# A change to a kernel

A Trainium2 kernel in raw Bass. Each change is traced through the code before it is run; then its result is given, and at the end why.

## The inputs

From the reference program:

~~~python
D_MODEL = 1024
BATCH = 1
SEQ = 4096
DEPTH = 1
CHUNK = 64
D_MIX = D_MODEL
D_SSM = D_MIX // 2
SSM_GROUP = 16
SSM_GROUPS = D_SSM // SSM_GROUP
SSM_STATE = 64
D_ATTN = D_MIX - D_SSM
HEAD_DIM = 64
N_Q_HEADS = D_ATTN // HEAD_DIM
N_KV_HEADS = 2
Q_PER_KV = N_Q_HEADS // N_KV_HEADS
WINDOW = 128
WINDOW_CHUNKS = WINDOW // CHUNK
NUM_BUCKETS = 32
MAX_DISTANCE = 128
RMS_EPS = 1e-6
NEG_INF = -1e30
KV_WIDTH = N_KV_HEADS * HEAD_DIM
SPLITS = (D_SSM, 2 * D_SSM, 2 * D_SSM + D_ATTN, 2 * D_SSM + D_ATTN + KV_WIDTH, 2 * D_SSM + D_ATTN + 2 * KV_WIDTH)
D_IN = 2 * D_SSM + D_ATTN + 2 * KV_WIDTH + D_ATTN
kernel_name = "hymba_s5_swa_sink_hybrid"
_drawn_inputs = setup_inputs
def setup_inputs(seed: int = 0) -> dict:
    key = jax.random.key(seed)
    ks = jax.random.split(key, 18)
    f32 = jnp.float32
    nrm = lambda k, shp, sc: jax.random.normal(k, shp, f32) * sc
    x = jax.random.normal(ks[0], (BATCH, SEQ, D_MODEL), f32)
    norm_g = 1.0 + nrm(ks[1], (DEPTH, D_MODEL), 0.02)
    w_in = nrm(ks[2], (DEPTH, D_MODEL, D_IN), D_MODEL ** -0.5)
    ssm_lambda_re = -0.5 + nrm(ks[3], (DEPTH, SSM_GROUPS, SSM_STATE), 0.01)
    ssm_lambda_im = (jnp.pi * jnp.arange(SSM_STATE, dtype=f32))[None, None, :] + nrm(ks[4], (DEPTH, SSM_GROUPS, SSM_STATE), 0.01)
    ssm_log_dt = jax.random.uniform(ks[5], (DEPTH, SSM_GROUPS), f32, math.log(1e-3), math.log(1e-1))
    ssm_b_re = nrm(ks[6], (DEPTH, SSM_GROUPS, SSM_STATE, SSM_GROUP), (2 * SSM_GROUP) ** -0.5)
    ssm_b_im = nrm(ks[7], (DEPTH, SSM_GROUPS, SSM_STATE, SSM_GROUP), (2 * SSM_GROUP) ** -0.5)
    ssm_c_re = nrm(ks[8], (DEPTH, SSM_GROUPS, SSM_GROUP, SSM_STATE), SSM_STATE ** -0.5)
    ssm_c_im = nrm(ks[9], (DEPTH, SSM_GROUPS, SSM_GROUP, SSM_STATE), SSM_STATE ** -0.5)
    ssm_d = nrm(ks[10], (DEPTH, D_SSM), 1.0)
    ssm_glu_w = nrm(ks[11], (DEPTH, D_SSM, D_SSM), D_SSM ** -0.5)
    ssm_glu_b = nrm(ks[12], (DEPTH, D_SSM), 0.01)
    attn_sinks = nrm(ks[13], (DEPTH, N_Q_HEADS), 0.5)
    rel_bias = nrm(ks[14], (NUM_BUCKETS, N_Q_HEADS), 0.1)
    w_out = nrm(ks[15], (DEPTH, D_MIX, D_MODEL), D_MIX ** -0.5)
    final_norm_g = 1.0 + nrm(ks[16], (D_MODEL,), 0.02)
    return {"x": x, "norm_g": norm_g, "w_in": w_in,
            "ssm_lambda_re": ssm_lambda_re, "ssm_lambda_im": ssm_lambda_im, "ssm_log_dt": ssm_log_dt,
            "ssm_b_re": ssm_b_re, "ssm_b_im": ssm_b_im, "ssm_c_re": ssm_c_re, "ssm_c_im": ssm_c_im,
            "ssm_d": ssm_d, "ssm_glu_w": ssm_glu_w, "ssm_glu_b": ssm_glu_b,
            "attn_sinks": attn_sinks, "rel_bias": rel_bias, "w_out": w_out, "final_norm_g": final_norm_g}
def setup_inputs(seed=0):
    import zlib
    import numpy as np
    out = dict(_drawn_inputs(seed))
    spreads = {}
    factors = {'norm_g': 8.0,
     'ssm_lambda_re': 64.0,
     'ssm_lambda_im': 32.072,
     'ssm_log_dt': 33.352,
     'ssm_b_re': 45.496,
     'ssm_b_im': 45.56,
     'ssm_c_re': 45.312,
     'ssm_c_im': 45.736,
     'ssm_glu_b': 64.0,
     'attn_sinks': 8.0,
     'rel_bias': 8.0,
     'final_norm_g': 8.198}
    for name, (base, spread) in spreads.items():
        noise = np.random.default_rng([zlib.crc32(name.encode()), seed]).standard_normal(out[name].shape)
        drawn = base * np.exp(spread * noise) if base else spread * noise
        out[name] = __import__('jax').numpy.asarray(drawn.astype(out[name].dtype))
    for name, factor in factors.items():
        out[name] = (out[name] * factor).astype(out[name].dtype)
    return out
~~~

## The kernel

This version passes the check below. Parts that the changes do not touch are left out, as marked.

~~~python
import math
from contextlib import ExitStack
import numpy as np
import concourse.bass as bass
from concourse import mybir
F32 = mybir.dt.float32
F16 = mybir.dt.float16
I32 = mybir.dt.int32
ALU = mybir.AluOpType
ACT = mybir.ActivationFunctionType
AX = mybir.AxisListType.X
ABSMAX = bass.bass_isa.ReduceOp.absmax
ds = bass.ds
P = 128
SEQ, D = 4096, 1024
KT = D // P
D_SSM, GROUP, STATE = 512, 16, 64
GROUPS = D_SSM // GROUP
HEADS, HD = 8, 64
CHUNK = 64
BUCKETS, MAX_DISTANCE = 32, 128
EPS = 1e-6
NEG_INF = -1e30
D_IN = 2304
U0, GS0, Q0, K0, V0, GA0 = 0, 512, 1024, 1536, 1664, 1792
STEP = P // GROUP
NCH = SEQ // STEP
LINE = 192
# ... lines 29 to 42 left out
class Chain:
    def __init__(self, eng, sem, base=0):
        self.eng, self.sem, self.base, self.n = eng, sem, base, 0
    def link(self, ins):
        self.n += 1
        ins.then_inc(self.sem, 1)
        self.eng.wait_ge(self.sem, self.base + self.n)
class Layer:
# ... lines 51 to 53 left out
        self.ws = d("ws", [GROUPS, P, 5 * P])
        self.lines = d("lines", [HEADS, CHUNK, LINE])
        self.u_rows = d("u_rows", [SEQ, D_SSM])
        self.q_t = d("q_t", [P, SEQ // CHUNK, 4, CHUNK])
        self.k_t = d("k_t", [P, CHUNK + SEQ])
        self.v_rows = d("v_rows", [CHUNK + SEQ, P])
        self.gs_t = d("gs_t", [4, P, SEQ])
        self.ga_t = d("ga_t", [4, P, SEQ])
        self.y_t = d("y_t", [D_SSM, STEP, NCH])
    def sb(self, ctx, name, shape, dt=F32):
        return ctx.enter_context(self.nc.sbuf_tensor(f"{self.stage}_{name}", shape, dt))
    def ps(self, ctx, name, shape, dt=F32):
        return ctx.enter_context(self.nc.psum_tensor(f"{self.stage}_{name}", shape, dt))
    def sem(self, ctx, *names):
        got = [ctx.enter_context(self.nc.semaphore(f"{self.stage}_{n}")) for n in names]
        return got if len(got) > 1 else got[0]
    def build(self):
        self.stage = "all"
        with ExitStack() as ctx:
            self.ident = self.sb(ctx, "ident", [P, P])
            self.theta_hi = self.sb(ctx, "theta_hi", [P, GROUPS])
            self.theta_lo = self.sb(ctx, "theta_lo", [P, GROUPS])
            self.rho = self.sb(ctx, "rho", [P, GROUPS])
            self.bias_all = self.sb(ctx, "bias_all", [P, 2, 4, P])
# ... lines 78 to 120 stand in the diff
            ct_done, c_ready, pw_ready, g_ready, ca_ready, bb_ready, wt_done, w_copied, w_swapped, k_done, k_copied = \
# ... lines 122 to 131 stand in the diff
                def load(dst, src, sem=loaded):
                    sp.dma_start(dst, src).then_inc(sem, 16)
                    n_loads[0] += 1
                with nc.allow_non_contiguous_dma(reason="small transposed parameters"):
                    for half in (slice(0, H2), slice(H2, P)):
# ... lines 137 to 140 left out
                    load(b0[0:H2], re)
                    load(b0[H2:P], im)
                    load(b0s[0:H2], im)
                    load(b0s[H2:P], re)
                    load(skip[:, :], i["ssm_d"][0].rearrange("(g h) -> h g", h=GROUP))
                    cre, cim = (i[n][0].rearrange("(a g) h p -> (g h) a p", a=4) for n in ("ssm_c_re", "ssm_c_im"))
# ... lines 147 to 152 stand in the diff
                sp.wait_ge(w2_ready, 1)
                sp.dma_start(self.ws[:, :, 4 * P:5 * P].rearrange("g p c -> p g c"),
                             w2[:, :, :, :].rearrange("p g l h -> p g (l h)")).then_inc(stored, 16)
                sp.wait_ge(kpad_ready, 1)
                for j in range(STEP):
# ... lines 158 to 168 stand in the diff
                nc.scalar.activation(s("dt"), s("ldt"), ACT.Exp).then_inc(dt_ready, 1)
                act.wait_ge(arg_ready, 1)
                nc.scalar.activation(s("mag"), s("decay"), ACT.Exp).then_inc(decay_ready, 1)
                act.wait_ge(reduced, 1)
                nc.scalar.activation(s("sin"), s("ang"), ACT.Sin)
# ... lines 174 to 180 stand in the diff
                tt = lambda o, a, b, op: c.link(nc.vector.tensor_tensor(o, a, b, op))
                ts = lambda o, a, x, y, op0, op1: c.link(nc.vector.tensor_scalar(o, a, x, y, op0, op1))
# ... lines 183 to 192 stand in the diff
                tt(s("phi"), s("lim"), s("dt"), M)
                nc.vector.tensor_scalar(s("turns"), s("phi"), 1.0 / TWO_PI, None, M).then_inc(arg_ready, 1)
                v.wait_ge(arg_ready, 1)
                ts(s("whole"), s("turns"), ROUND, ROUND, A, S)
                stt(s("ang"), s("whole"), -C1, s("phi"), M, A)
                stt(s("ang"), s("whole"), -C2, s("ang"), M, A)
                stt(s("ang"), s("whole"), -C3, s("ang"), M, A)
                nc.vector.tensor_scalar(s("ang"), s("ang"), 3.1415925, -3.1415925, ALU.min, ALU.max).then_inc(reduced, 1)
                v.wait_ge(reduced, 1)
# ... lines 202 to 238 left out
                nc.vector.tensor_tensor(pw[:, STEP, 1], s("a"), s("b"), A).then_inc(pw_ready, 1)
# ... lines 240 to 243 left out
                nc.vector.tensor_tensor(bb[:, :, :], bb[:, :, :], tv[:, :, :], A).then_inc(bb_ready, 1)
# ... lines 245 to 248 left out
                for j in range(STEP):
# ... lines 250 to 252 left out
                    if j < STEP - 1:
                        tt(g_in[:, :, j, :], g_in[:, :, j, :], tv[:, :, :], A)
                nc.vector.tensor_tensor(g_in[:, :, j, :], g_in[:, :, j, :], tv[:, :, :], A).then_inc(g_ready, 1)
                for l in range(STEP + 1):
                    tt(ca[:, :, l, :], c1[:, :, :], over_h(pw[:, l, 0]), M)
                    tt(tv[:, :, :], c2[:, :, :], over_h(pw[:, l, 1]), M)
                    if l < STEP:
# ... lines 260 to 281 stand in the diff
                nc.gpsimd.memset(self.ident[:, :], 0.0).then_inc(ident_set, 1)
                g.wait_ge(ident_set, 1)
                nc.gpsimd.affine_select(out=self.ident[:, :], in_=self.ident[:, :], compare_op=ALU.not_equal, fill=1.0,
                                        base=0, pattern=[[-1, P]], channel_multiplier=1).then_inc(ident_ready, 1)
                g.wait_ge(pw_ready, 1)
                for t in range(STEP):
                    c.link(nc.gpsimd.tensor_tensor(w2[:, :, t, :], c2[:, :, :], over_h(pw[:, t + 1, 0]), ALU.mult))
                    c.link(nc.gpsimd.tensor_tensor(tp[:, :, :], c1[:, :, :], over_h(pw[:, t + 1, 1]), ALU.mult))
# ... lines 290 to 295 stand in the diff
                pe.wait_ge(c_loaded, 64)
                for v in range(2):
# ... lines 298 to 303 stand in the diff
                        pe.wait_ge(w_swapped, q - 1)
                    for a in range(4):
                        last = nc.tensor.transpose(in_ps[:, q % 2, a, :],
                                                   g_in[:, 4 * q + a].rearrange("p j h -> p (j h)"), self.ident[:, :])
                    last.then_inc(wt_done, 1)
                pe.wait_ge(ca_ready, 1)
                for q in range(GROUPS // 4):
                    if q >= 2:
                        pe.wait_ge(k_copied, q - 1)
                    for a in range(4):
                        g = 4 * q + a
# ... lines 315 to 441 stand in the diff
        ACCS = 3
        seen = {"d": 0, "a": 0}
        nth = []
        for e, _, _ in order:
# ... lines 446 to 448 left out
        with ExitStack() as ctx:
# ... lines 450 to 457 left out
            stage = {e: self.sb(ctx, f"stage_{e}", [P, 2, BLK]) for e in "da"}
# ... lines 459 to 461 left out
            squares, mean_ready, rstd_ready, xs_ready, t_done, hi_ready, lo_ready, acc_done = self.sem(
                ctx, "squares", "mean_ready", "rstd_ready", "xs_ready", "t_done", "hi_ready", "lo_ready", "acc_done")
            moved = {e: self.sem(ctx, f"moved_{e}") for e in "da"}
            stored = {e: [self.sem(ctx, f"stored_{e}{n}") for n in range(2)] for e in "da"}
            x_rows = i["x"][0].rearrange("(t p) d -> t p d", p=P)
            def load_x(sp, T, par):
                sp.wait_ge(xs_ready, T + 1)
                sp.dma_start(x_in[:, par, :], x_rows[ds(T, 1)].rearrange("a p d -> p (a d)")).then_inc(x_loaded[par], 16)
# ... lines 470 to 472 left out
            def dve_mean(v, T, par):
                v.wait_ge(squares, T + 1)
                nc.vector.tensor_scalar(stat[:, par, 1:2], stat[:, par, 0:1], 1.0 / D / X_SCALE ** 2, EPS / X_SCALE ** 2,
                                        ALU.mult, ALU.add).then_inc(mean_ready, 1)
# ... lines 477 to 483 left out
            def pe_transposes(pe, T, par):
                pe.wait_ge(xs_ready, T + 3)
                pe.wait_ge(lo_ready, T + 1)
                for k in range(KT):
                    last = nc.tensor.transpose(t_ps[:, par, k, :], xs[:, par, k * P:(k + 1) * P], self.ident[:, :])
                last.then_inc(t_done, 1)
            def act_hi(act, T, par, t, bp):
                act.wait_ge(t_done, T + 3)
                nc.scalar.copy(x_hi[:, bp, :, t * P:(t + 1) * P], t_ps[:, par]).then_inc(hi_ready, 1)
            def dve_lo(v, T, par, t, bp):
                v.wait_ge(hi_ready, T + 1)
                nc.vector.tensor_tensor(x_lo[:, bp, :, t * P:(t + 1) * P], t_ps[:, par], x_hi[:, bp, :, t * P:(t + 1) * P],
                                        ALU.subtract).then_inc(lo_ready, 1)
# ... lines 497 to 506 left out
            def _(sp):
                sp.sem_inc(q_stored, 16)
                for e in "da":
                    for n in range(2):
                        sp.sem_inc(stored[e][n], 16)
                def body(b, bp, more):
                    pos = b * BLK
                    for n, (e, kind, col) in enumerate(order):
                        if more and n % 4 == 0 and n < 16:
                            load_x(sp, (b + 1) * TILES + n // 4, n // 4 % 2)
                        if kind == "q" and col < Q - 1:
# ... lines 518 to 524 stand in the diff
                            continue
                        if kind == "k":
                            dst = self.k_t[:, ds(pos + CHUNK, BLK)]
                        elif kind == "u":
                            dst = self.u_rows[ds(pos + col * P, P), :]
                        elif kind == "v":
# ... lines 531 to 537 stand in the diff
                for n in range(2):
                    sp.wait_ge(stored["d"][n], 16 + 16 * NB * (ND - Q) // 2)
                    sp.wait_ge(stored["a"][n], 16 + 16 * NB * NA // 2)
            @block.scalar
            def _(act):
# ... lines 543 to 546 left out
                def body(b, bp, more):
                    for n, (e, kind, col) in enumerate(order):
                        if e == "a":
                            act.wait_ge(acc_done, len(order) * b + n + 1)
                            act.wait_ge(stored["a"][nth[n] % 2], 16 * (b * (NA // 2) + nth[n] // 2 + 1))
                            nc.scalar.activation(stage["a"][:, nth[n] % 2, :], acc[:, n % ACCS, :], ACT.Silu,
                                                 scale=self.unscale[:, 0:1]).then_inc(moved["a"], 1)
# ... lines 554 to 562 left out
            def _(v):
                v.sem_inc(moved["d"], ND)
                v.sem_inc(lo_ready, 2)
# ... lines 566 to 568 left out
                def body(b, bp, more):
                    for n, (e, kind, col) in enumerate(order):
                        if e == "d":
# ... lines 572 to 578 left out
                            else:
                                v.wait_ge(stored["d"][nth[n] % 2], 16 * (b * ((ND - Q) // 2) + (nth[n] - Q) // 2 + 1))
                                nc.vector.tensor_scalar(stage["d"][:, nth[n] % 2, :], acc[:, n % ACCS, :],
                                                        self.unscale[:, 0:1], None, ALU.mult).then_inc(moved["d"], 1)
# ... lines 583 to 591 left out
            def _(g):
                g.sem_inc(xs_ready, 2)
                def body(b, bp, more):
                    if more:
                        for t in range(TILES):
                            pool_scale(g, (b + 1) * TILES + t, t % 2)
                blocks(g, lambda T: pool_scale(g, T, T % 2), body)
            @block.tensor
            def _(pe):
                pe.sem_inc(t_done, 2)
                def body(b, bp, more):
                    pe.wait_ge(lo_ready, TILES * (b + 1) + 2)
                    for n, (e, kind, col) in enumerate(order):
                        p = n - ACCS
                        if p >= 0:
                            pe.wait_ge(moved[order[p][0]], per[order[p][0]] * (b + 1) + nth[p] + 1)
                        else:
                            p += len(order)
                            pe.wait_ge(moved[order[p][0]], per[order[p][0]] * b + nth[p] + 1)
                        out = acc[:, n % ACCS, :]
                        parts = ((x_hi, self.w_hi), (x_hi, self.w_lo), (x_lo, self.w_hi))
                        steps = [(k, x, w) for k in range(KT) for x, w in parts]
                        if kind == "v":
# ... lines 615 to 627 stand in the diff
                            pe_transposes(pe, (b + 1) * TILES + n // 4, n // 4 % 2)
                blocks(pe, lambda T: pe_transposes(pe, T, T % 2), body)
    def attention(self):
        nc, i, self.stage = self.nc, self.i, "attention"
        PAIRS = SEQ // P
        with ExitStack() as ctx:
# ... lines 634 to 665 left out
            def _(sp):
                def step(n, slot, at):
                    if has(at, 0):
                        if has(at, 4):
                            sp.wait_ge(scored, n - 3)
                        pos, sem = n * P, qk_loaded[slot]
# ... lines 672 to 675 left out
                    if has(at, 2):
# ... lines 677 to 679 left out
                        pos, sem = (n - 2) * P, vg_loaded[o]
# ... lines 681 to 686 left out
            def _(pe):
                def step(n, slot, at):
                    par = slot % 2
                    if has(at, 0):
# ... lines 691 to 693 left out
                        for kv in range(2):
                            rows = slice(64 * kv, 64 * kv + 64)
                            for e in range(2):
                                for pair in range(2):
                                    c = (2 * e + pair) * P
                                    last = nc.tensor.matmul(s_ps[:, par, kv, c:c + P],
# ... lines 700 to 781 left out
            def _(g):
                def step(n, slot, at):
                    if has(at, 1):
                        before = (slot + 3) % 4
                        g.wait_ge(inv_ready, n)
                        nc.gpsimd.tensor_tensor(s[:, before], s[:, before],
                                                m[:, before, 0, :].unsqueeze(2).to_broadcast([P, 8, P]), ALU.mult).then_inc(normed, 1)
                pipeline(g, step)
    def ssm_scan(self):
        nc, i, self.stage = self.nc, self.i, "ssm_scan"
        BLKS = NCH // P
# ... lines 793 to 796 left out
                rows = self.sb(tctx, "rows", [P, 2, STEP * D_SSM])
# ... lines 798 to 805 left out
                def _(sp):
                    for b in range(BLKS):
                        if b >= 2:
                            sp.wait_ge(grouped_a, b - 1)
                            sp.wait_ge(grouped_d, b - 1)
                        sp.dma_start(rows[:, b % 2, :], src[b]).then_inc(rows_in[b % 2], 16)
                @block.gpsimd
                def _(g):
                    nc.gpsimd.iota(kk[:, :], pattern=[[1, NCH]], base=0, channel_multiplier=0,
                                   allow_small_or_imprecise_dtypes=True).then_inc(counted, 1)
                    g.wait_ge(counted, 1)
# ... lines 817 to 851 left out
                def _(act):
                    mover(act, 0, nc.scalar.copy, moved_a, grouped_a)
                @block.vector
                def _(v):
                    mover(v, 1, nc.vector.tensor_copy, moved_d, grouped_d)
# ... lines 857 to 888 left out
            def _(sp):
                def step(n, slot, at):
                    if has(at, 0):
                        if has(at, 4):
                            sp.wait_ge(y_done, n - 3)
                        sp.dma_start(w[:, slot], self.ws[ds(n, 1)].rearrange("a p (v c) -> p (a v) c", v=5)).then_inc(w_in[slot], 16)
                    if has(at, 3):
                        sp.wait_ge(y_moved, n - 2)
                        o = (slot + 1) % 2
                        for t in range(STEP):
                            sp.dma_start(y_dst[ds(n - 3, 1), t].rearrange("a h k -> h (a k)"),
                                         ys[t * GROUP:(t + 1) * GROUP, o, :]).then_inc(y_out[o], 16)
                pipeline(sp, step)
                for n in range(2):
                    sp.wait_ge(y_out[n], 16 * STEP * GROUPS // 2)
# ... lines 904 to 992 left out
            def _(g):
                for par in range(2):
                    nc.gpsimd.memset(pc[:, par, 0:1], 0.0).then_inc(zeroed, 1)
                    nc.gpsimd.memset(psn[:, par, 0:1], 0.0).then_inc(zeroed, 1)
                g.wait_ge(zeroed, 4)
                def step(n, slot, at):
                    o = (slot + 1) % 2
                    if has(at, 1):
                        g.wait_ge(scanned, n)
                        if has(at, 3):
                            g.wait_ge(y_done, n - 2)
                        nc.gpsimd.tensor_tensor(pc[:, o, 1:], z[:, o, :], cos[:, o, :], ALU.mult)
                        nc.gpsimd.tensor_tensor(psn[:, o, 1:], z[:, o, :], sin[:, o, :], ALU.mult).then_inc(spread, 1)
                pipeline(g, step)
    def out_projection(self):
        nc, i, self.stage = self.nc, self.i, "out_projection"
        BLK = 512
# ... lines 1010 to 1175 left out
            def _(g):
                def step(n, par, at):
                    if has(at, 0):
                        if has(at, 2):
                            g.wait_ge(out_done, 4 * (n - 1))
                        nc.gpsimd.tensor_copy(cat[:, par, 4:8, :], self.y_attn[:, :, ds(n * BLK, BLK)]).then_inc(attn_copied, 1)
                    if has(at, 1):
                        for t in range(4):
                            g.wait_ge(mean_ready, (n - 1) * 4 + t + 1)
                            nc.gpsimd.tensor_tensor(stat[:, t % 2, 2:3], stat[:, t % 2, 1:2], self.minus_half[:, :],
                                                    ALU.pow).then_inc(rstd_ready, 1)
                pipeline(g, step)
_INS = ["x", "norm_g", "w_in", "ssm_lambda_re", "ssm_lambda_im", "ssm_log_dt", "ssm_b_re", "ssm_b_im", "ssm_c_re",
        "ssm_c_im", "ssm_d", "ssm_glu_w", "ssm_glu_b", "attn_sinks", "rel_bias", "w_out", "final_norm_g"]
def kernel(**inputs):
# ... lines 1191 to 1196 left out
    for name, a in given.items():
        arrays[f"in_{name}"] = a
        ins[name] = nc.dram_tensor(f"in_{name}", a.shape, mybir.dt.from_np(a.dtype), kind="ExternalInput").ap()
# ... lines 1200 to 1203 left out
~~~

## The check

Each version is built for the chip and then run in the instruction-level simulator with its race detector on. The run must end, and the outputs must be finite and agree with the reference within bounds. A version can fail by a data race, a semaphore race, a deadlock, NaN or inf, wrong values, a read of memory that it has not written, or a refusal by the build. The simulator fills memory that was never written with NaN and refuses most reads of bytes that still belong to an earlier tile.

## Change 1, to the kernel above

~~~diff
--- before.py
+++ after.py
@@ -78,43 +78,56 @@
             self.bias_first = self.sb(ctx, "bias_first", [P, 2, 4, P])
             self.sink = self.sb(ctx, "sink", [P, 8])
             self.minus_half = self.sb(ctx, "minus_half", [P, 1])
-            self.ssm_parameters()
-            self.bias_tables()
             with ExitStack() as wctx:
-                self.w_hi = self.sb(wctx, "w_hi", [P, KT, D_IN], F16)
-                self.w_lo = self.sb(wctx, "w_lo", [P, KT, D_IN], F16)
+                self.w_parts = self.sb(wctx, "w_parts", [P, KT + 2, D_IN])
+                parts = self.w_parts[:, :, :].bitcast(F16)
+                self.w_hi, self.w_lo = parts[:, :, 0:D_IN], parts[:, :, D_IN:]
                 self.unscale = self.sb(wctx, "unscale", [P, 2])
-                self.split_w_in()
+                self.preparation()
                 self.in_projection()
             self.y_attn = self.sb(ctx, "y_attn", [P, 4, SEQ])
             self.attention()
             self.ssm_scan()
             self.out_projection()
-    def ssm_parameters(self):
-        nc, i, self.stage = self.nc, self.i, "ssm_parameters"
+    def preparation(self):
+        nc, i, self.stage = self.nc, self.i, "preparation"
         with ExitStack() as ctx:
             sb = lambda n, s: self.sb(ctx, n, s)
             H2 = P // 2
-            small = sb("small", [P, 32, GROUPS])
-            row = {}
+            spare = self.w_parts[:, 0:2, :].rearrange("p a m -> p (a m)")
+            wide = [P, GROUPS, GROUP]
+            WIDE = GROUPS * GROUP
+            row, taken = {}, [0]
+            def in_spare(n):
+                taken[0] += n
+                return spare[:, taken[0] - n:taken[0]]
+            small = in_spare(32 * GROUPS).rearrange("p (n g) -> p n g", g=GROUPS)
+            c_nat = in_spare(8 * P).rearrange("p (v a c) -> p v a c", v=2, a=4)
+            b0, b0s, tv, tp = (in_spare(WIDE).rearrange("p (g h) -> p g h", h=GROUP) for _ in range(4))
             def s(name):
                 return small[:, row.setdefault(name, len(row)), :]
             pw = sb("pw", [P, STEP + 1, 2, GROUPS])
-            b0, b0s = sb("b0", [P, GROUPS, GROUP]), sb("b0s", [P, GROUPS, GROUP])
-            bb, bbs = sb("bb", [P, GROUPS, GROUP]), sb("bbs", [P, GROUPS, GROUP])
-            c_nat = sb("c_nat", [P, 2, 4, P])
-            c1, c2 = sb("c1", [P, GROUPS, GROUP]), sb("c2", [P, GROUPS, GROUP])
-            tv, tp = sb("tv", [P, GROUPS, GROUP]), sb("tp", [P, GROUPS, GROUP])
+            bb, bbs = sb("bb", wide), sb("bbs", wide)
+            c1, c2 = sb("c1", wide), sb("c2", wide)
             g_in = sb("g_in", [P, GROUPS, STEP, GROUP])
             ca = sb("ca", [P, GROUPS, STEP + 1, GROUP])
             w2 = sb("w2", [P, GROUPS, STEP, GROUP])
-            w_in = sb("w_in_ssm", [P, GROUPS, 2, P])
+            w_in = sb("w_in_ssm", [P, 2, 4, 2, P])
             kpad = sb("kpad", [GROUP, GROUPS, (2 * STEP - 1) * GROUP])
             skip = sb("skip", [GROUP, GROUPS])
             skip_eye = sb("skip_eye", [GROUP, GROUPS, GROUP])
+            table = sb("table", [BUCKETS, HEADS])
+            hot = sb("hot", [BUCKETS, LINE])
+            line = sb("line", [HEADS, LINE])
+            zeros = sb("zeros", [P, P])
+            gain = sb("gain", [P, KT])
+            most = sb("most", [P, KT])
+            gain_scaled = sb("gain_scaled", [P, KT])
+            top = sb("top", [P, 4])
             ct_ps = self.ps(ctx, "ct_ps", [P, 2, 4, P])
             in_ps = self.ps(ctx, "in_ps", [P, 2, 4, P])
             k_ps = self.ps(ctx, "k_ps", [P, 2, 4, P])
+            line_ps = self.ps(ctx, "line_ps", [P, 512])
             loaded, c_loaded, ident_set, ident_ready, dt_ready, decay_ready, reduced, trig_ready, dve, pool = self.sem(
                 ctx, "loaded", "c_loaded", "ident_set", "ident_ready", "dt_ready", "decay_ready", "reduced",
                 "trig_ready", "dve", "pool")
@@ -122,10 +135,23 @@
                 self.sem(ctx, "ct_done", "c_ready", "pw_ready", "g_ready", "ca_ready", "bb_ready", "wt_done", "w_copied",
                          "w_swapped", "k_done", "k_copied")
             kpad_ready, w2_ready, stored, arg_ready = self.sem(ctx, "kpad_ready", "w2_ready", "stored", "arg_ready")
+            w_stored = [self.sem(ctx, f"w_stored{n}") for n in range(2)]
+            bias_loaded, line_done, line_ready, lines_out, bias_in, bias_ready, zeroed, padded, masked = self.sem(
+                ctx, "bias_loaded", "line_done", "line_ready", "lines_out", "bias_in", "bias_ready", "zeroed", "padded",
+                "masked")
+            g_loaded, most_ready, gained, top_ready, all_ready, scale_ready, hi_ready, lo_ready = self.sem(
+                ctx, "g_loaded", "most_ready", "gained", "top_ready", "all_ready", "scale_ready", "hi_ready", "lo_ready")
+            w_loaded = [self.sem(ctx, f"w_loaded{k}") for k in range(KT)]
+            w_rows = i["w_in"][0].rearrange("(k p) m -> k p m", p=P)
             n_loads = [0]
-            wide = [P, GROUPS, GROUP]
             def over_h(x):
                 return x.unsqueeze(2).to_broadcast(wide)
+            def column_parts():
+                same = lambda a, b: (lambda x: x[:, a:b],) * 2
+                def heads(a, kv):
+                    return (lambda x: x[:, a + kv * 256:a + kv * 256 + 256].rearrange("p (r d) -> p r d", r=4),
+                            lambda x: x[:, a:a + 512].rearrange("p (r v d) -> p v r d", v=2, r=4)[:, kv])
+                return same(U0, Q0), heads(Q0, 0), heads(Q0, 1), same(K0, GA0), heads(GA0, 0), heads(GA0, 1)
             block = ctx.enter_context(nc.Block())
             @block.sync
             def _(sp):
@@ -147,6 +173,36 @@
                     for v, (x, y) in enumerate(((cre, cim), (cim, cre))):
                         sp.dma_start(c_nat[:, v, :, 0:H2], x).then_inc(c_loaded, 16)
                         sp.dma_start(c_nat[:, v, :, H2:P], y).then_inc(c_loaded, 16)
+                    sp.dma_start(gain[:, :], i["norm_g"][0].rearrange("(k p) -> p k", p=P)).then_inc(g_loaded, 16)
+                sp.dma_start(table[:, :], i["rel_bias"]).then_inc(bias_loaded, 16)
+                sp.dma_start(hot[:, :], i["one_hot"]).then_inc(bias_loaded, 16)
+                for k in range(KT):
+                    sp.dma_start(self.w_parts[:, k + 2, :], w_rows[k]).then_inc(w_loaded[k], 16)
+                sink = i["attn_sinks"][0].rearrange("(k p r) -> r k p", k=2, p=2)
+                with nc.allow_non_contiguous_dma(reason="sinks, one by one"):
+                    for r in range(2):
+                        for e in range(2):
+                            for k in range(2):
+                                sp.dma_start(self.sink[64 * r:64 * r + 64, 4 * k + 2 * e:4 * k + 2 * e + 2],
+                                             sink[r, k].partition_broadcast(64)).then_inc(padded, 16)
+                sp.wait_ge(zeroed, 1)
+                sp.dma_start(self.k_t[:, 0:CHUNK], zeros[:, 0:CHUNK]).then_inc(padded, 16)
+                sp.dma_start(self.v_rows[0:CHUNK, :], zeros[0:CHUNK, :]).then_inc(padded, 16)
+                sp.wait_ge(line_ready, 1)
+                sp.dma_start(self.lines, line[:, :].unsqueeze(1).to_broadcast([HEADS, CHUNK, LINE])).then_inc(lines_out, 16)
+                sp.wait_ge(lines_out, 16)
+                for kv in range(2):
+                    for r in range(2):
+                        rows = slice(64 * r, 64 * r + 64)
+                        for e, c0, key, n in ((1, 0, 0, P), (0, 0, 64, 64), (0, 64, 0, 64)):
+                            src = bass.AP(self.lines.tensor, self.lines.offset + (kv * 4 + r) * CHUNK * LINE + 63 + key,
+                                          [[LINE - 1, 64], [2 * CHUNK * LINE, 2], [1, n]])
+                            sp.dma_start(self.bias_all[rows, kv, 2 * e:2 * e + 2, c0:c0 + n], src).then_inc(bias_in, 16)
+                for q in range(GROUPS // 4):
+                    sp.wait_ge(w_copied, q + 1)
+                    sp.wait_ge(w_swapped, q + 1)
+                    sp.dma_start(self.ws[4 * q:4 * q + 4, :, 0:2 * P].rearrange("g p c -> p g c"),
+                                 w_in[:, q % 2].rearrange("p g v c -> p g (v c)")).then_inc(w_stored[q % 2], 16)
                 sp.wait_ge(ca_ready, 1)
                 sp.dma_start(self.ws[:, :, 3 * P:4 * P].rearrange("g p c -> p g c"),
                              ca[:, :, 1:, :].rearrange("p g l h -> p g (l h)")).then_inc(stored, 16)
@@ -158,11 +214,10 @@
                     lo = (STEP - 1 - j) * GROUP
                     sp.dma_start(self.ws[:, j * GROUP:(j + 1) * GROUP, 2 * P:3 * P].rearrange("g h c -> h g c"),
                                  kpad[:, :, lo:lo + P]).then_inc(stored, 16)
-                sp.wait_ge(w_copied, GROUPS // 4)
-                sp.wait_ge(w_swapped, GROUPS // 4)
-                sp.dma_start(self.ws[:, :, 0:2 * P].rearrange("g p c -> p g c"),
-                             w_in[:, :, :, :].rearrange("p g v c -> p g (v c)")).then_inc(stored, 16)
-                sp.wait_ge(stored, 16 * (STEP + 3))
+                sp.wait_ge(stored, 16 * (STEP + 2))
+                for n in range(2):
+                    sp.wait_ge(w_stored[n], 16 * GROUPS // 8)
+                sp.wait_ge(padded, 16 * (8 + 2))
             @block.scalar
             def _(act):
                 act.wait_ge(loaded, 16 * n_loads[0])
@@ -174,7 +229,18 @@
                 nc.scalar.activation(s("sin_half"), s("ang"), ACT.Sin, scale=0.5).then_inc(trig_ready, 1)
                 for q in range(GROUPS // 4):
                     act.wait_ge(wt_done, q + 1)
-                    nc.scalar.copy(w_in[:, 4 * q:4 * q + 4, 0, :], in_ps[:, q % 2]).then_inc(w_copied, 1)
+                    if q >= 2:
+                        act.wait_ge(w_stored[q % 2], 16 * (q // 2))
+                    nc.scalar.copy(w_in[:, q % 2, :, 0, :], in_ps[:, q % 2]).then_inc(w_copied, 1)
+                act.wait_ge(w2_ready, 1)
+                act.wait_ge(scale_ready, 1)
+                for k in range(KT):
+                    if k >= 2:
+                        act.wait_ge(lo_ready, k - 1)
+                    for frm, to in column_parts():
+                        last = nc.scalar.activation(to(self.w_hi[:, k, :]), frm(self.w_parts[:, k + 2, :]), ACT.Identity,
+                                                    scale=gain_scaled[:, k:k + 1])
+                    last.then_inc(hi_ready, 1)
             @block.vector
             def _(v):
                 c = Chain(v, dve)
@@ -183,10 +249,15 @@
                 stt = lambda o, a, x, b, op0, op1: c.link(nc.vector.scalar_tensor_tensor(
                     out=o, in0=a, scalar=x, in1=b, op0=op0, op1=op1))
                 M, A, S = ALU.mult, ALU.add, ALU.subtract
+                nc.vector.memset(self.minus_half[:, :], -0.5)
+                nc.vector.memset(zeros[:, :], 0.0).then_inc(zeroed, 1)
+                c.link(nc.vector.memset(kpad[:, :, 0:(STEP - 1) * GROUP], 0.0))
                 v.wait_ge(ct_done, 1)
                 for half, sign in ((slice(0, H2), 1.0), (slice(H2, P), -1.0)):
                     ts(c1[half].rearrange("p (a g) h -> p a (g h)", a=4), ct_ps[half, 0], sign, None, M, ALU.bypass)
                 ts(c2[:, :, :].rearrange("p (a g) h -> p a (g h)", a=4), ct_ps[:, 1], -1.0, None, M, ALU.bypass)
+                v.wait_ge(line_done, 1)
+                nc.vector.tensor_copy(line[:, :], line_ps[0:HEADS, 0:LINE]).then_inc(line_ready, 1)
                 v.wait_ge(loaded, 16 * n_loads[0])
                 v.wait_ge(dt_ready, 1)
                 tt(s("decay"), s("lre"), s("dt"), M)
@@ -260,22 +331,51 @@
                         tt(ca[:, :, l, :], ca[:, :, l, :], tv[:, :, :], A)
                 nc.vector.tensor_tensor(ca[:, :, l, :], ca[:, :, l, :], tv[:, :, :], A).then_inc(ca_ready, 1)
                 for q in range(GROUPS // 4):
+                    v.wait_ge(w_loaded[q], 16)
+                    nc.vector.tensor_reduce(most[:, q:q + 1], self.w_parts[:, q + 2, :], AX, ALU.max,
+                                            apply_absolute_value=True).then_inc(most_ready, 1)
                     v.wait_ge(wt_done, q + 1)
                     v.wait_ge(w_copied, q + 1)
-                    nc.vector.tensor_copy(w_in[:, 4 * q:4 * q + 4, 1, 0:H2], in_ps[:, q % 2, :, H2:P])
-                    nc.vector.tensor_scalar(w_in[:, 4 * q:4 * q + 4, 1, H2:P], in_ps[:, q % 2, :, 0:H2], -1.0, None,
+                    nc.vector.tensor_copy(w_in[:, q % 2, :, 1, 0:H2], in_ps[:, q % 2, :, H2:P])
+                    nc.vector.tensor_scalar(w_in[:, q % 2, :, 1, H2:P], in_ps[:, q % 2, :, 0:H2], -1.0, None,
                                             M).then_inc(w_swapped, 1)
-                c.link(nc.vector.memset(kpad[:, :, 0:(STEP - 1) * GROUP], 0.0))
+                    v.wait_ge(k_done, q + 1)
+                    nc.vector.tensor_copy(kpad[:, 4 * q:4 * q + 4, (STEP - 1) * GROUP:],
+                                          k_ps[0:GROUP, q % 2]).then_inc(k_copied, 1)
+                v.wait_ge(g_loaded, 16)
+                v.wait_ge(most_ready, KT)
+                nc.vector.tensor_tensor(most[:, :], most[:, :], gain[:, :], M).then_inc(gained, 1)
+                v.wait_ge(gained, 1)
+                nc.vector.tensor_reduce(top[:, 0:1], most[:, :], AX, ALU.max, apply_absolute_value=True).then_inc(top_ready, 1)
                 v.wait_ge(ident_ready, 1)
                 tt(skip_eye[:, :, :], self.ident[0:GROUP, 0:GROUP].unsqueeze(1).to_broadcast([GROUP, GROUPS, GROUP]),
                    skip[:, :].unsqueeze(2).to_broadcast([GROUP, GROUPS, GROUP]), M)
-                for q in range(GROUPS // 4):
-                    v.wait_ge(k_done, q + 1)
-                    nc.vector.tensor_copy(kpad[:, 4 * q:4 * q + 4, (STEP - 1) * GROUP:],
-                                          k_ps[0:GROUP, q % 2]).then_inc(k_copied, 1)
                 v.wait_ge(k_copied, GROUPS // 4)
                 tap0 = kpad[:, :, (STEP - 1) * GROUP:STEP * GROUP]
                 nc.vector.tensor_tensor(tap0, tap0, skip_eye[:, :, :], A).then_inc(kpad_ready, 1)
+                v.wait_ge(all_ready, 1)
+                ts(top[:, 2:3].bitcast(I32), top[:, 1:2].bitcast(I32), 0x7F800000, None, ALU.bitwise_and, ALU.bypass)
+                ts(top[:, 2:3], top[:, 2:3], 2.0 ** -100, None, ALU.max, ALU.bypass)
+                c.link(nc.vector.reciprocal(top[:, 3:4], top[:, 2:3]))
+                ts(top[:, 3:4], top[:, 3:4], 2.0 ** 14, None, M, ALU.bypass)
+                nc.vector.tensor_scalar(gain_scaled[:, :], gain[:, :], top[:, 3:4], None, M).then_inc(scale_ready, 1)
+                ts(self.unscale[:, 0:1], top[:, 2:3], 2.0 ** -19, None, M, ALU.bypass)
+                ts(self.unscale[:, 1:2], top[:, 2:3], 2.0 ** -22, None, M, ALU.bypass)
+                v.wait_ge(bias_in, 16 * 12)
+                nc.vector.tensor_copy(self.bias_first[:, :, :, :], self.bias_all[:, :, :, :]).then_inc(bias_ready, 1)
+                v.wait_ge(bias_ready, 1)
+                nc.vector.memset(self.bias_first[:, :, 0:2, 64:128], NEG_INF).then_inc(masked, 1)
+                v.wait_ge(masked, 1)
+                for k in range(KT):
+                    v.wait_ge(hi_ready, k + 1)
+                    if k >= 2:
+                        v.wait_ge(lo_ready, k - 1)
+                    for frm, to in column_parts():
+                        last = nc.vector.scalar_tensor_tensor(out=to(self.w_lo[:, k, :]), in0=frm(self.w_parts[:, k + 2, :]),
+                                                              scalar=gain_scaled[:, k:k + 1], in1=to(self.w_hi[:, k, :]),
+                                                              op0=M, op1=S)
+                    last.then_inc(lo_ready, 1)
+                v.wait_ge(lo_ready, KT)
             @block.gpsimd
             def _(g):
                 c = Chain(g, pool)
@@ -290,6 +390,8 @@
                     if t < STEP - 1:
                         c.link(nc.gpsimd.tensor_tensor(w2[:, :, t, :], w2[:, :, t, :], tp[:, :, :], ALU.subtract))
                 nc.gpsimd.tensor_tensor(w2[:, :, t, :], w2[:, :, t, :], tp[:, :, :], ALU.subtract).then_inc(w2_ready, 1)
+                g.wait_ge(top_ready, 1)
+                nc.gpsimd.partition_all_reduce(top[:, 1:2], top[:, 0:1], P, ABSMAX).then_inc(all_ready, 1)
             @block.tensor
             def _(pe):
                 pe.wait_ge(ident_ready, 1)
@@ -298,6 +400,8 @@
                     for a in range(4):
                         last = nc.tensor.transpose(ct_ps[:, v, a, :], c_nat[:, v, a, :], self.ident[:, :])
                 last.then_inc(ct_done, 1)
+                pe.wait_ge(bias_loaded, 32)
+                nc.tensor.matmul(line_ps[0:HEADS, 0:LINE], table[:, :], hot[:, :], start=True, stop=True).then_inc(line_done, 1)
                 pe.wait_ge(g_ready, 1)
                 for q in range(GROUPS // 4):
                     if q >= 2:
@@ -315,127 +419,15 @@
                         last = nc.tensor.matmul(k_ps[0:GROUP, q % 2, a, :], bb[:, g, :],
                                                 ca[:, g, 0:STEP, :].rearrange("p l h -> p (l h)"), start=True, stop=True)
                     last.then_inc(k_done, 1)
-    def bias_tables(self):
-        nc, i, self.stage = self.nc, self.i, "bias_tables"
-        with ExitStack() as ctx:
-            table = self.sb(ctx, "table", [BUCKETS, HEADS])
-            hot = self.sb(ctx, "hot", [BUCKETS, LINE])
-            line = self.sb(ctx, "line", [HEADS, LINE])
-            zeros = self.sb(ctx, "zeros", [P, P])
-            line_ps = self.ps(ctx, "line_ps", [P, 512])
-            loaded, line_done, line_ready, lines_out, bias_in, bias_ready, zeroed, padded, masked = self.sem(
-                ctx, "loaded", "line_done", "line_ready", "lines_out", "bias_in", "bias_ready", "zeroed", "padded", "masked")
-            block = ctx.enter_context(nc.Block())
-            count = [0]
-            @block.sync
-            def _(sp):
-                sp.dma_start(table[:, :], i["rel_bias"]).then_inc(loaded, 16)
-                sp.dma_start(hot[:, :], i["one_hot"]).then_inc(loaded, 16)
-                sink = i["attn_sinks"][0].rearrange("(k p r) -> r k p", k=2, p=2)
-                with nc.allow_non_contiguous_dma(reason="sinks, one by one"):
-                    for r in range(2):
-                        for e in range(2):
-                            for k in range(2):
-                                sp.dma_start(self.sink[64 * r:64 * r + 64, 4 * k + 2 * e:4 * k + 2 * e + 2],
-                                             sink[r, k].partition_broadcast(64)).then_inc(padded, 16)
-                                count[0] += 16
-                sp.wait_ge(zeroed, 1)
-                sp.dma_start(self.k_t[:, 0:CHUNK], zeros[:, 0:CHUNK]).then_inc(padded, 16)
-                sp.dma_start(self.v_rows[0:CHUNK, :], zeros[0:CHUNK, :]).then_inc(padded, 16)
-                sp.wait_ge(line_ready, 1)
-                sp.dma_start(self.lines, line[:, :].unsqueeze(1).to_broadcast([HEADS, CHUNK, LINE])).then_inc(lines_out, 16)
-                sp.wait_ge(lines_out, 16)
-                for head in range(HEADS):
-                    kv, pair, r = head // 4, head // 2 % 2, head % 2
-                    rows = slice(64 * r, 64 * r + 64)
-                    for e, c0, key in ((1, 0, 0), (1, 64, 64), (0, 0, 64), (0, 64, 0)):
-                        src = bass.AP(self.lines.tensor, self.lines.offset + head * CHUNK * LINE + 63 + key,
-                                      [[LINE - 1, 64], [1, 64]])
-                        sp.dma_start(self.bias_all[rows, kv, 2 * e + pair, c0:c0 + 64], src).then_inc(bias_in, 16)
-                sp.wait_ge(padded, count[0] + 32)
-            @block.tensor
-            def _(pe):
-                pe.wait_ge(loaded, 32)
-                nc.tensor.matmul(line_ps[0:HEADS, 0:LINE], table[:, :], hot[:, :], start=True, stop=True).then_inc(line_done, 1)
-            @block.vector
-            def _(v):
-                nc.vector.memset(self.minus_half[:, :], -0.5)
-                nc.vector.memset(zeros[:, :], 0.0).then_inc(zeroed, 1)
-                v.wait_ge(line_done, 1)
-                nc.vector.tensor_copy(line[:, :], line_ps[0:HEADS, 0:LINE]).then_inc(line_ready, 1)
-                v.wait_ge(bias_in, 16 * 4 * HEADS)
-                nc.vector.tensor_copy(self.bias_first[:, :, :, :], self.bias_all[:, :, :, :]).then_inc(bias_ready, 1)
-                v.wait_ge(bias_ready, 1)
-                nc.vector.memset(self.bias_first[:, :, 0:2, 64:128], NEG_INF).then_inc(masked, 1)
-                v.wait_ge(masked, 1)
-    def split_w_in(self):
-        nc, i, self.stage = self.nc, self.i, "split_w_in"
-        with ExitStack() as ctx:
-            raw = self.sb(ctx, "w_raw", [P, KT, D_IN])
-            gain = self.sb(ctx, "gain", [P, KT])
-            most = self.sb(ctx, "most", [P, KT])
-            top = self.sb(ctx, "top", [P, 4])
-            g_in, gained, reduced, top_ready, all_ready, dve, scale_ready, hi_ready, lo_ready = self.sem(
-                ctx, "g_in", "gained", "reduced", "top_ready", "all_ready", "dve", "scale_ready", "hi_ready", "lo_ready")
-            w_in_sem = [self.sem(ctx, f"w_loaded{k}") for k in range(KT)]
-            w = i["w_in"][0].rearrange("(k p) m -> p k m", p=P)
-            plain = ((4 * P, K0, P), (5 * P, GS0, 4 * P), (13 * P, U0, 4 * P), (17 * P, V0, P))
-            block = ctx.enter_context(nc.Block())
-            @block.sync
-            def _(sp):
-                with nc.allow_non_contiguous_dma(reason="one column of gains"):
-                    sp.dma_start(gain[:, :], i["norm_g"][0].rearrange("(k p) -> p k", p=P)).then_inc(g_in, 16)
-                for k in range(KT):
-                    for to, frm, n in plain:
-                        sp.dma_start(raw[:, k, to:to + n], w[:, k, frm:frm + n]).then_inc(w_in_sem[k], 16)
-                    for to, frm in ((0, Q0), (9 * P, GA0)):
-                        for kv in range(2):
-                            dst = raw[:, k, to:to + 4 * P].rearrange("p (r v d) -> p v r d", r=4, v=2)
-                            sp.dma_start(dst[:, kv], w[:, k, frm + kv * 256:frm + kv * 256 + 256].rearrange(
-                                "p (r d) -> p r d", r=4)).then_inc(w_in_sem[k], 16)
-            @block.vector
-            def _(v):
-                c = Chain(v, dve)
-                v.wait_ge(g_in, 16)
-                for k in range(KT):
-                    v.wait_ge(w_in_sem[k], 8 * 16)
-                    nc.vector.tensor_scalar(raw[:, k, :], raw[:, k, :], gain[:, k:k + 1], None, ALU.mult).then_inc(gained, 1)
-                    v.wait_ge(gained, k + 1)
-                    nc.vector.tensor_reduce(most[:, k:k + 1], raw[:, k, :], AX, ALU.max,
-                                            apply_absolute_value=True).then_inc(reduced, 1)
-                v.wait_ge(reduced, KT)
-                nc.vector.tensor_reduce(top[:, 0:1], most[:, :], AX, ALU.max).then_inc(top_ready, 1)
-                v.wait_ge(all_ready, 1)
-                c.link(nc.vector.tensor_scalar(top[:, 2:3].bitcast(I32), top[:, 1:2].bitcast(I32), 0x7F800000, None,
-                                               ALU.bitwise_and))
-                c.link(nc.vector.tensor_scalar(top[:, 2:3], top[:, 2:3], 2.0 ** -100, None, ALU.max))
-                c.link(nc.vector.reciprocal(top[:, 3:4], top[:, 2:3]))
-                c.link(nc.vector.tensor_scalar(self.unscale[:, 0:1], top[:, 2:3], 2.0 ** -19, None, ALU.mult))
-                c.link(nc.vector.tensor_scalar(self.unscale[:, 1:2], top[:, 2:3], 2.0 ** -22, None, ALU.mult))
-                nc.vector.tensor_scalar(top[:, 3:4], top[:, 3:4], 2.0 ** 14, None, ALU.mult).then_inc(scale_ready, 1)
-                v.wait_ge(scale_ready, 1)
-                for k in range(KT):
-                    v.wait_ge(hi_ready, k + 1)
-                    nc.vector.scalar_tensor_tensor(out=self.w_lo[:, k, :], in0=raw[:, k, :], scalar=top[:, 3:4],
-                                                   in1=self.w_hi[:, k, :], op0=ALU.mult, op1=ALU.subtract).then_inc(lo_ready, 1)
-                v.wait_ge(lo_ready, KT)
-            @block.gpsimd
-            def _(g):
-                g.wait_ge(top_ready, 1)
-                nc.gpsimd.partition_all_reduce(top[:, 1:2], top[:, 0:1], P, ABSMAX).then_inc(all_ready, 1)
-            @block.scalar
-            def _(act):
-                act.wait_ge(scale_ready, 1)
-                for k in range(KT):
-                    nc.scalar.activation(self.w_hi[:, k, :], raw[:, k, :], ACT.Identity, scale=top[:, 3:4]).then_inc(hi_ready, 1)
     def in_projection(self):
         nc, i, self.stage = self.nc, self.i, "in_projection"
         BLK, TILES = 512, 4
         NB = SEQ // BLK
         X_SCALE = 32.0
-        order = [("d", "q", 0), ("a", "gs", 5), ("d", "q", 1), ("a", "gs", 6), ("d", "q", 2), ("a", "gs", 7),
-                 ("d", "q", 3), ("a", "gs", 8), ("d", "k", 4), ("a", "ga", 9), ("d", "u", 0), ("a", "ga", 10),
-                 ("d", "u", 1), ("a", "ga", 11), ("d", "u", 2), ("a", "ga", 12), ("d", "u", 3), ("d", "v", 0)]
+        order = [("d", "q", 0), ("a", "gs", 0), ("d", "q", 1), ("a", "gs", 1), ("d", "q", 2), ("a", "gs", 2),
+                 ("d", "q", 3), ("a", "gs", 3), ("d", "k", 0), ("a", "ga", 0), ("d", "u", 0), ("a", "ga", 1),
+                 ("d", "u", 1), ("a", "ga", 2), ("d", "u", 2), ("a", "ga", 3), ("d", "u", 3), ("d", "v", 0)]
+        first_column = {"gs": GS0, "q": Q0, "k": K0, "ga": GA0}
         Q = 4
         ND = sum(e == "d" for e, _, _ in order)
         NA = len(order) - ND
@@ -518,7 +510,6 @@
                             continue
                         sp.wait_ge(moved[e], per[e] * (b + 1) + nth[n] + 1)
                         src = stage[e][:, nth[n] % 2, :]
-                        r = {"gs": col - 5, "ga": col - 9}.get(kind)
                         if kind == "q":
                             sp.dma_start(self.q_t[:, ds(b * (BLK // CHUNK), BLK // CHUNK)],
                                          q_stage[:, :, :, :]).then_inc(q_stored, 16)
@@ -531,7 +522,7 @@
                             dst = self.v_rows[ds(pos + CHUNK, BLK), :].rearrange("(t p) d -> p t d", p=P)
                             src = src.rearrange("p (t d) -> p t d", t=TILES)
                         else:
-                            dst = {"gs": self.gs_t, "ga": self.ga_t}[kind][r, :, ds(pos, BLK)]
+                            dst = {"gs": self.gs_t, "ga": self.ga_t}[kind][col, :, ds(pos, BLK)]
                         sp.dma_start(dst, src).then_inc(stored[e][nth[n] % 2], 16)
                 blocks(sp, lambda T: load_x(sp, T, T % 2), body)
                 sp.wait_ge(q_stored, 16 + 16 * NB)
@@ -615,13 +606,14 @@
                             for t in range(TILES):
                                 for m, (k, x, w) in enumerate(steps):
                                     last = nc.tensor.matmul(out[:, t * P:(t + 1) * P], x[:, bp, k, t * P:(t + 1) * P],
-                                                            w[:, k, 17 * P:18 * P], start=m == 0, stop=m == len(steps) - 1)
+                                                            w[:, k, V0:V0 + P], start=m == 0, stop=m == len(steps) - 1)
                         else:
                             for m, (k, x, w) in enumerate(steps):
                                 if kind == "u":
-                                    lhs, rhs = x[:, bp, k, col * P:(col + 1) * P], w[:, k, 13 * P:17 * P]
+                                    lhs, rhs = x[:, bp, k, col * P:(col + 1) * P], w[:, k, U0:U0 + 512]
                                 else:
-                                    lhs, rhs = w[:, k, col * P:(col + 1) * P], x[:, bp, k, :]
+                                    c0 = first_column[kind] + col * P
+                                    lhs, rhs = w[:, k, c0:c0 + P], x[:, bp, k, :]
                                 last = nc.tensor.matmul(out, lhs, rhs, start=m == 0, stop=m == len(steps) - 1)
                         last.then_inc(acc_done, 1)
                         if more and n % 4 == 3 and n < 16:
~~~

### Trace

1. Hunks in order.
 - `build`: one `preparation()` replaces three stages. `w_parts` [128, 10, 2304] fp32 carries `w_hi`/`w_lo` as F16 halves of each row. `small`, `c_nat`, `b0`, `b0s`, `tv`, `tp` move into rows 0-1. `w_in` shrinks to two slots. Bias and gain buffers, `line_ps` and many semaphores are added.
 - Sync: gain, table, hot, raw rows, sinks, zeros, lines and bias loads are added, then per-q stores on `w_stored[q % 2]`.
 - Scalar: the `w_in` slot wait, then the hi loop.
 - Vector: memsets move to the front, and the line copy is added. The q loop now holds the weight reduce, the swap and the kpad copy; scale, bias and lo loops follow.
 - Pool: an all-reduce. Tensor: the line matmul. `in_projection`: column offsets follow the original `w_in` order.

2. Spare room: 32·32 + 8·128 + 4·512 = 4096 elements, against 2·2304 = 4608. It fits. The raw row k lands at row k+2, so the raw loads do not touch the spare.

3. Space in `preparation`, bytes per partition. Held outside: 512 + 384 + 8192 + 32 + 4 = 9124, plus 92160 + 8 for the weights. Inside: pw 2304, bb/bbs/c1/c2 8192, g_in 16384, ca 18432, w2 16384, w_in 8192, kpad 30720, skip 128, skip_eye 2048, the rest about 2192; together 104976. The total is 206268, under the about 208 KiB that remain after the descriptor scratch. PSUM takes 2+2+2+1 = 7 banks of 8.

4. Does hi/lo overwrite raw data too early? Hi at k=2 writes the first half of row 2, which is raw row 0. `act.wait_ge(lo_ready, k - 1)` asks for 1, so lo 0 has read raw 0; hi 0 ran before lo 0, since lo waits for `hi_ready`. At k=7 it asks for 6, so lo 5 is done, and row 7 is raw 5. Lo k waits for `hi_ready` k+1 and `lo_ready` k-1. For k=0,1 the targets are spare: `tp` is read by Pool before `w2_ready`, which Scalar awaits, and the Vector users of `small` and `tv` precede `scale_ready`. `c_nat` is read before `ct_done`, which Vector awaits. Nothing overlaps.

5. The two `w_in` slots. Scalar at q=2 waits for `w_stored[0]` at 16, at q=7 for `w_stored[1]` at 48. Vector writes the slot only after `w_copied` q+1, so it inherits that wait. Each slot semaphore has one store in flight, and the end wait is 16·32//8 = 64 = four stores. The counts agree.

6. Bias loads: 2 kv · 2 r · 3 = 12 DMAs, matching `v.wait_ge(bias_in, 16 * 12)`. The largest index with key 0 and n=128 is 63·191 + 63 + 127 = 12223, inside the head's 64·192 = 12288. `padded` gets 8 + 2 increments, as awaited.

7. Order on the Sync queue before the stores: `zeroed` comes from Vector's first instructions. `line_ready` follows `line_done`, and the Tensor queue reaches that matmul after the transposes and `bias_loaded` 32, both DMAs issued earlier. Sync therefore reaches its q loop, and nothing in it has to happen first for the bias part.

8. Now the Vector q loop against Tensor. Vector per trip: wait `w_loaded[q]`, reduce, wait `wt_done` q+1, wait `w_copied` q+1, swap with `.then_inc(w_swapped, 1)`, then, in the same trip, `v.wait_ge(k_done, q + 1)` and the copy with `.then_inc(k_copied, 1)`. Before the change, the k copies were a second loop after all eight swaps.
 Tensor is unchanged: a first loop over all q with `pe.wait_ge(w_swapped, q - 1)` for q >= 2 and `last.then_inc(wt_done, 1)`; then `pe.wait_ge(ca_ready, 1)`; then a second loop whose matmuls carry `last.then_inc(k_done, 1)`. Are these really separate loops? `pe.wait_ge(ca_ready, 1)` stands at the outer indentation between them, and the second `for q in range(GROUPS // 4):` follows it. They are.

9. By hand. Tensor q=0: wt_done 1. q=1: wt_done 2. q=2 waits `w_swapped` >= 1. Scalar copies q=0 and q=1, w_copied 2. Vector q=0: `w_loaded[0]` is 16 from an early DMA, wt_done 1 and w_copied 1 are met, and the swap gives w_swapped 1. Vector then waits `k_done` >= 1. Tensor q=2 passes with w_swapped 1 and gives wt_done 3. Tensor q=3 waits `w_swapped` >= 2. That increment belongs to Vector's trip q=1, which lies behind the `k_done` wait. The only `k_done` increments belong to Tensor's second loop, behind q=3 to q=7 of the first.

10. Can another queue break the cycle? `w_swapped` is incremented only by Vector's `tensor_scalar`, and `k_done` only by the k matmuls. Each engine has its own instruction stream and program counter, as the Trainium skill says in its architecture overview, and a wait holds the later instructions of that stream. Scalar can still finish q=2 after the first store, and then waits for wt_done 4. Sync stores q=0, then waits for w_swapped 2. Neither increments the two semaphores. The cycle is closed on every schedule.

11. Remaining places, briefly. `gain_scaled` is written before `scale_ready`. The column offsets match `column_parts`: q heads from Q0, gs from GS0, v at V0, u at U0. These lie past the stall and do not alter it.

12. Ranking: the memory reuse and the counts hold where the lines are printed. The certain fault is the wait cycle between Vector at q=0 on `k_done` >= 1 and Tensor at q=3 on `w_swapped` >= 2. No access before it is unordered on the printed lines. The forecast is a deadlock in the preparation stage.

Verdict before the run: it deadlocks (chance of passing: 3 in 100).

### Result

The version deadlocked.

~~~text
DeadlockException: Deadlock detected!
simulate(): machine quiescent with 43 timeline(s) still parked — deadlock:
  core 0 I-108: parked on SemWait { wait: SyncWait { sync_type: semaphore, id: 118, ant_name: Some("preparation_w_swapped"), wait_mode: sem_ge_imm, wait_value: Some(2), wait_reg: None }, receive_overhead_ns: 0 }
  core 0 I-161: parked on SemWait { wait: SyncWait { sync_type: semaphore, id: 116, ant_name: Some("preparation_wt_done"), wait_mode: sem_ge_imm, wait_value: Some(4), wait_reg: None }, receive_overhead_ns: 4 }
  core 0 I-525: parked on SemWait { wait: SyncWait { sync_type: semaphore, id: 119, ant_name: Some("preparation_k_done"), wait_mode: sem_ge_imm, wait_value: Some(1), wait_reg: None }, receive_overhead_ns: 7 }
  core 0 I-730: parked on SemWait { wait: SyncWait { sync_type: semaphore, id: 139, ant_name: Some("preparation_top_ready"), wait_mode: sem_ge_imm, wait_value: Some(1), wait_reg: None }, receive_overhead_ns: 35 }
  core 0 I-760: parked on SemWait { wait: SyncWait { sync_type: semaphore, id: 118, ant_name: Some("preparation_w_swapped"), wait_mode: sem_ge_imm, wait_value: Some(2), wait_reg: None }, receive_overhead_ns: 29 }
[cut]
~~~

## Trying a fix

Step 9 already finds this cycle: I-525 is Vector's wait for `preparation_k_done` 1, and a wait for `preparation_w_swapped` 2 is Tensor's at q=3. I-161, `preparation_wt_done` 4, is Scalar behind it. The message is cut. The repair must let all eight swaps precede any `k_done` wait.

~~~diff
--- before.py
+++ after.py
@@ -340,4 +340,5 @@
                     nc.vector.tensor_scalar(w_in[:, q % 2, :, 1, H2:P], in_ps[:, q % 2, :, 0:H2], -1.0, None,
                                             M).then_inc(w_swapped, 1)
+                for q in range(GROUPS // 4):
                     v.wait_ge(k_done, q + 1)
                     nc.vector.tensor_copy(kpad[:, 4 * q:4 * q + 4, (STEP - 1) * GROUP:],
~~~

Vector now gives all eight `w_swapped` increments without `k_done`, so Tensor reaches its second loop, whose `k_copied` waits Vector serves trip by trip. Scalar's slot waits need only Sync's stores, which need copies and swaps. No buffer or count changes, and `kpad` is still complete before `kpad_ready`. The main risk is a later fault, such as a reuse of `w_parts` rows on left-out lines or a changed column, that the stall hid. Chance of passing: 84 in 100.

The patched version passed the check.

The run confirms that the split loop ends the stall and that the rest of the change, `w_parts` reuse included, passes in the simulator; the patched version was not run on a chip. The patch cures the fault and adds no wait. The repair did not have to put all eight swaps before the first `k_done` wait: Tensor's first loop asks for `w_swapped` 6 at most, at q=7, so six swaps are enough to let it reach its second loop. It gives up the merged trip: the k copies again follow all eight swaps. Merging Tensor's two loops, with `ca_ready` awaited before the first k matmul, is another place. No run tested any other hunk alone.

## Why change 1 failed

A wait holds everything behind it in its engine's stream, so the increment that a wait needs must not lie, on another engine, behind a wait that only instructions behind the first wait can satisfy. Here Tensor's wait for `w_swapped` 2 needs an increment behind Vector's `k_done` wait, and every `k_done` increment stands behind that wait of Tensor's. The rule comes from the code's waits and increments; the Trainium skill's architecture overview adds that the engines synchronize only through semaphores. Before the change, the separate Vector loop for the k copies matched Tensor's order. A chip would hang too (not run).

The trace in hindsight. Steps 8 and 9 hold and decided it, and step 10's Scalar and Sync waits agree with the message. The recounted sums hold: 206268 bytes, 12223 inside 12288, 64 for four stores. The deadlock comes before the hi and lo loops, so the failing run says nothing on step 4; the patched version, which keeps them, ran through in the simulator.

To carry over. When two loops on one engine are merged, compare the new order of its waits and increments with the partner engine's order. The partner's loops may stay separate if no cycle of waits results: run the first trips of both and see whether an awaited increment lies behind a wait that only instructions behind the waiting one can satisfy, whether in a later trip or in a later loop.
